# A change to a kernel

A Trainium2 kernel in raw Bass. Each change is traced through the code before it is run; then its result is given, and at the end why.

## The inputs

From the reference program:

~~~python
D_MODEL = 1024
BATCH = 1
SEQ = 512
DEPTH = 1
CHUNK = 64
Q_BLOCK = 128
N_HEADS = 8
HEAD_DIM = 64
ATTN_WIDTH = N_HEADS * 2 * HEAD_DIM
POOL_WINDOWS = (2, 4, 8, 16)
POOL_GROUP = 128
N_POOL_GROUPS = len(POOL_WINDOWS)
POOL_WIDTH = N_POOL_GROUPS * POOL_GROUP
IN_WIDTH = 3 * ATTN_WIDTH + POOL_WIDTH
N_BRANCHES = 2
N_BUCKETS = 32
MAX_DISTANCE = 128
MEM_LEN = 256
X_HEADS = 4
X_HEAD_DIM = D_MODEL // X_HEADS
N_EXPERTS = 32
TOP_K = 4
D_FF = D_MODEL
SWIGLU_ALPHA = 1.702
SWIGLU_LIMIT = 7.0
MOE_BLOCK = 128
EPS = 1e-6
kernel_name = "hybrid_diffattn_pool_moe_chunk_causal"
_drawn_inputs = setup_inputs
def setup_inputs(seed: int = 0) -> dict:
    key = jax.random.key(seed)
    ks = iter(jax.random.split(key, 40))
    L = DEPTH
    f32 = jnp.float32
    def nrm(shape, scale):
        return jax.random.normal(next(ks), shape, f32) * scale
    def gain(shape):
        return 1.0 + nrm(shape, 0.05)
    return {
        "x": nrm((BATCH, SEQ, D_MODEL), 1.0),
        "mem": nrm((BATCH, MEM_LEN, D_MODEL), 1.0),
        "norm_mix_g": gain((L, D_MODEL)),
        "w_in": nrm((L, D_MODEL, IN_WIDTH), D_MODEL ** -0.5),
        "lambda_q1": nrm((L, HEAD_DIM), 0.1),
        "lambda_k1": nrm((L, HEAD_DIM), 0.1),
        "lambda_q2": nrm((L, HEAD_DIM), 0.1),
        "lambda_k2": nrm((L, HEAD_DIM), 0.1),
        "rel_bias": nrm((N_BUCKETS, N_HEADS), 0.5),
        "subln_g": gain((L, 2 * HEAD_DIM)),
        "w_attn_up": nrm((L, ATTN_WIDTH, D_MODEL), ATTN_WIDTH ** -0.5),
        "pool_mix": nrm((L, N_POOL_GROUPS, POOL_GROUP, POOL_GROUP), POOL_GROUP ** -0.5),
        "pool_scale": 1.0 + nrm((L, POOL_WIDTH), 0.1),
        "w_pool_up": nrm((L, POOL_WIDTH, D_MODEL), POOL_WIDTH ** -0.5),
        "w_gate": nrm((L, D_MODEL, N_BRANCHES * D_MODEL), D_MODEL ** -0.5),
        "b_gate": nrm((L, N_BRANCHES * D_MODEL), 0.1),
        "w_out": nrm((L, D_MODEL, D_MODEL), D_MODEL ** -0.5),
        "norm_x_g": gain((L, D_MODEL)),
        "norm_mem_g": gain((L, D_MODEL)),
        "w_xq": nrm((L, D_MODEL, D_MODEL), D_MODEL ** -0.5),
        "w_xkv": nrm((L, D_MODEL, 2 * D_MODEL), D_MODEL ** -0.5),
        "w_xo": nrm((L, D_MODEL, D_MODEL), D_MODEL ** -0.5),
        "norm_ffn_g": gain((L, D_MODEL)),
        "w_router": nrm((L, D_MODEL, N_EXPERTS), D_MODEL ** -0.5),
        "b_router": nrm((L, N_EXPERTS), 0.01),
        "w_gu": nrm((L, N_EXPERTS, D_MODEL, 2 * D_FF), D_MODEL ** -0.5),
        "b_gu": nrm((L, N_EXPERTS, 2 * D_FF), 0.01),
        "w_down": nrm((L, N_EXPERTS, D_FF, D_MODEL), D_FF ** -0.5),
        "b_down": nrm((L, N_EXPERTS, D_MODEL), 0.01),
        "final_norm_g": gain((D_MODEL,)),
    }
def setup_inputs(seed=0):
    import zlib
    import numpy as np
    out = dict(_drawn_inputs(seed))
    spreads = {}
    factors = {'norm_x_g': 4.396, 'b_gu': 8.0, 'b_down': 8.0}
    for name, (base, spread) in spreads.items():
        noise = np.random.default_rng([zlib.crc32(name.encode()), seed]).standard_normal(out[name].shape)
        drawn = base * np.exp(spread * noise) if base else spread * noise
        out[name] = __import__('jax').numpy.asarray(drawn.astype(out[name].dtype))
    for name, factor in factors.items():
        out[name] = (out[name] * factor).astype(out[name].dtype)
    return out
~~~

## The kernel

This version passes the check below. Parts that the changes do not touch are left out, as marked.

~~~python
import math
from contextlib import ExitStack
import concourse.bass as bass
from concourse import mybir
from concourse.alu_op_type import AluOpType as ALU
F32 = mybir.dt.float32
F32R = mybir.dt.float32r
BF16 = mybir.dt.bfloat16
I32 = mybir.dt.int32
U32 = mybir.dt.uint32
ACT = mybir.ActivationFunctionType
AX = mybir.AxisListType
P = 128
D = 1024
KT = D // P
T = 512
TT = T // P
# ... lines 18 to 22 left out
MEM = 256
XH = 4
E = 32
TOPK = 4
CAP = 96
# ... lines 28 to 34 stand in the diff
LAM_INIT = 0.8 - 0.6 * math.exp(0.0)
RELW = 640
NEG = -1e30
LIMIT = 7.0
ALPHA = 1.702
RING = 4
# ... lines 41 to 43 left out
QTS = (0, 3, 1, 2)
UW = 2048
# ... lines 46 to 56 left out
        self.name, self.c, self.index = name, c, index
        self.first_unit, self.units = first_unit, units
        self.end_unit = first_unit + units
        self.emptier = emptier
        self.emptied = order + 1
        self.bank = 4 * (index % 2)
def plan_chunks():
    chunks, unit, emptied = [], 0, {"act": 0, "dve": 0, "fill": 0}
    for name, n, units, emptier in GROUPS:
        for _ in range(n):
# ... lines 67 to 71 left out
CHUNKS, DENSE_UNITS = plan_chunks()
assert DENSE_UNITS % RING == 0
OF = {name: [c for c in CHUNKS if c.name == name] for name, *_ in GROUPS}
FILL = OF["q"][1:] + OF["k"][1:] + OF["v"][1:] + OF["g0"]
TILE_MMS = 3 * KT
CHUNK_MMS = 4 * TILE_MMS
# ... lines 78 to 102 left out
    at = 0
# ... lines 104 to 108 left out
def build(nc, A, out):
    with ExitStack() as ctx:
        def at(name, kb, shape, dt=F32):
            return nc.alloc_sbuf_tensor_at(name, shape, dt, offset=SB0 + int(kb * KB))
# ... lines 113 to 121 left out
        def sem(name):
            return ctx.enter_context(nc.semaphore(name))
# ... lines 124 to 126 left out
        whi = at("whi", 32, [P, RING, UW], F32R)
        wlo = at("wlo", 64, [P, RING, UW], F32R)
# ... lines 129 to 136 left out
        hxThi = at("hxThi", 96, [P, KT, T], F32R)
        hxTlo = at("hxTlo", 112, [P, KT, T], F32R)
        oThi = at("oThi", 96, [P, KT, T], F32R)
        oTlo = at("oTlo", 112, [P, KT, T], F32R)
        hfa = at("hfa", 136, [P, 2, D])
        hf_tile = [hfa[:, t % 2, :] for t in range(TT)]
        xT = at("xT", 152, [P, 2, KT, P])
# ... lines 144 to 151 left out
        X = at("X", 160, [P, TT, D])
        kxT = at("kxT", 128, [P, KT, MEM])
        vx = at("vx", 136, [P, MEM // P, D])
# ... lines 155 to 163 left out
        mixlo = at("mixlo", 192, [P, 4, T], F32R)
        mem_raw = at("mem_raw", 176, [P, MEM // P, D])
        mThi = at("mThi", 160, [P, KT, MEM], F32R)
        mTlo = at("mTlo", 168, [P, KT, MEM], F32R)
# ... lines 168 to 179 stand in the diff
        xg = at("xg", 96, [CAP, D])
        xhi = at("xhi", 100, [P, KT, P], F32R)
        xlo = at("xlo", 104, [P, KT, P], F32R)
        glu = at("glu", 108, [CAP, D])
# ... lines 184 to 193 left out
        ident = small("ident", [P, P])
# ... lines 195 to 198 left out
        stat = small("stat", [P, 5, 4])
# ... lines 200 to 208 left out
        xst = small("xst", [P, 4, 4])
# ... lines 210 to 237 left out
        logit = later("logit", [P, TT, E])
        top8 = later("top8", [P, TT, 8])
# ... lines 240 to 249 left out
        nth = later("nth", [P, TT, E])
# ... lines 251 to 276 left out
        brt = at("brt", 149, [P, E])
# ... lines 278 to 285 left out
        ps = ctx.enter_context(nc.psum_tensor("ps", [P, 8, 512], F32))
# ... lines 287 to 291 left out
        hi_done, lo_done, unit_used = sem("hi_done"), sem("lo_done"), sem("unit_used")
        act_emptied, dve_emptied = sem("act_emptied"), sem("dve_emptied")
# ... lines 294 to 300 left out
        sq_done, norm_ready, turned, turn_hi, turn_lo = (
            sem(n) for n in ("sq_done", "norm_ready", "turned", "turn_hi", "turn_lo"))
# ... lines 303 to 314 left out
        tile_filled, tile_emptied, gate0_ready = sem("tile_filled"), sem("tile_emptied"), sem("gate0_ready")
        rel_negated = sem("rel_negated")
        merged_f, merged_h, merged_l = sem("merged_f"), sem("merged_h"), sem("merged_l")
        xl_ps, xneg, xexp, xp_ready, xpT_ps, xpT_ready, xo_ps, xo_hi, xo_lo = (
            sem(n) for n in ("xl_ps", "xneg", "xexp", "xp_ready", "xpT_ps", "xpT_ready", "xo_ps", "xo_hi", "xo_lo"))
        bias3_ready, hf_ready, hf_stored, xT_ps, xT_ready, xT_half = (
            sem(n) for n in ("bias3_ready", "hf_ready", "hf_stored", "xT_ps", "xT_ready", "xT_half"))
        cap_ready, flat_part, table_step = sem("cap_ready"), sem("flat_part"), sem("table_step")
        x_summed, ffn_mean, ffn_rstd, wr_scaled = (sem(n) for n in ("x_summed", "ffn_mean", "ffn_rstd", "wr_scaled"))
        rl_ps, top_sub, top_exp, chosen_ready, rank_ps, count_ps, dest_ready, ctl_ready = (
            sem(n) for n in ("rl_ps", "top_sub", "top_exp", "chosen_ready", "rank_ps", "count_ps", "dest_ready",
                             "ctl_ready"))
# ... lines 327 to 333 stand in the diff
            sem(n) for n in ("idx_copied", "gathered", "x_turned", "x_hi", "x_ready"))
        pads_zeroed = sem("pads_zeroed")
        order_ready, shift_ready, low_zeroed = sem("order_ready"), sem("shift_ready"), sem("low_zeroed")
# ... lines 337 to 348 left out
        NORM_X, NORM_MEM, NORM_HX, NORM_FFN, NORM_OUT = range(5)
        SQ_BEFORE = {NORM_X: 0, NORM_MEM: TT, NORM_HX: TT + 2, NORM_FFN: 2 * TT + 2}
        W = {"q": (A["w_in"][0], 0), "k": (A["w_in"][0], D), "v": (A["w_in"][0], 2 * D), "u": (A["w_in"][0], 3 * D),
# ... lines 352 to 362 left out
        def _(sp):
            for t in range(TT):
                sp.dma_start(x_raw[:, t, :], A["x"][0, t * P:(t + 1) * P, :]).then_inc(x_in[t], 16)
            def dense_unit(u):
                ch, half = UNITS[u]
                w, col = W[ch.name]
# ... lines 369 to 371 left out
                dst = raw[:, u % RING, :].rearrange("p (k n) -> p k n", k=4)
# ... lines 373 to 428 left out
        def _(pool):
# ... lines 430 to 493 left out
            pool.wait_ge(mix_lo, 4)
            pool.wait_ge(mix_hi, 4)
            for t in range(MEM // P):
# ... lines 497 to 503 stand in the diff
            pool.wait_ge(xo_ps, 2 * XH)
            pool.dma_start(gain_ffn[:, :], A["norm_ffn_g"][0:1, :].broadcast_to([P, D])).then_inc(gains_in, 16)
            pool.wait_ge(bias3_ready, 1)
            pool.dma_start(brt[:, :], A["b_router"][0:1, :].broadcast_to([P, E])).then_inc(gains_in, 16)
# ... lines 508 to 676 left out
        def _(act):
# ... lines 678 to 684 left out
            def prep_to(end):
                while prepared[0] < min(end, DENSE_UNITS + RING):
                    prep(prepared[0])
                    prepared[0] += 1
# ... lines 689 to 698 left out
            def read_chunk(ch, tile, last=4, extra=None, held_back=0):
                act.wait_ge(unit_used, ch.end_unit)
                if extra:
                    act.wait_ge(*extra)
                for i in range(last):
                    ins = tile(i, ps[:, ch.bank + i, :])
                ins.then_inc(act_emptied, 1)
                prep_to(ch.end_unit + RING - held_back)
# ... lines 707 to 747 left out
            for it in range(STEPS + 4):
# ... lines 749 to 763 left out
                if it < STEPS:
                    n = P * (QTS[it % TT] + 1)
                    act.wait_ge(z_ready, 2 * it + 2)
                    for m in range(2):
                        s.activation(zexp[:, it % 2, m, 0:n], zexp[:, it % 2, m, 0:n], ACT.Exp, scale=-1.0,
                                     bias=att[:, it % 8, m:m + 1], accum_out=att[:, it % 8, 4 + m:5 + m]
# ... lines 770 to 799 left out
            def gate1_evac(ch):
                read_chunk(ch, lambda i, b: s.activation(
                    gate1[:, 4 * ch.c + i, :], b, ACT.Sigmoid,
                    bias=vecT[:, bg + 8 + 4 * ch.c + i:bg + 8 + 4 * ch.c + i + 1]))
            gate1_evac(OF["g1"][0])
            mg = vec_column("norm_mem_g")
            for k in range(KT):
                act.wait_ge(turned, KT + k // 2 * 2 + 2)
                s.activation(mThi[:, k, :], ps[:, OF["mt"][0].bank + k // 2, k % 2 * MEM:(k % 2 + 1) * MEM], ACT.Copy,
                             scale=vecT[:, mg + k:mg + k + 1]).then_inc(turn_hi, 1)
            gate1_evac(OF["g1"][1])
            for ch in OF["yb"]:
                act.wait_ge(dve_emptied, ch.emptied)
                prep_to(ch.end_unit + RING)
            for k in range(KT):
                act.wait_ge(merged_f, k + 1)
                s.activation(mergedhi[:, k, :], branch[:, k, :], ACT.Copy).then_inc(merged_h, 1)
            for ch in OF["xk"]:
                read_chunk(ch, lambda i, b: s.activation(kxT[:, 4 * ch.c + i, :], b[:, 0:MEM], ACT.Copy),
                           extra=(merged_l, KT))
            for ch in OF["xv"]:
                read_chunk(ch, lambda i, b: s.activation(vx[:, i, ch.c * 512:ch.c * 512 + 512], b, ACT.Copy), last=2)
            for half in range(2):
                act.wait_ge(dve_emptied, OF["out"][half].emptied)
                squares(NORM_HX, (2 * half, 2 * half + 1), lambda t: X[:, t, :], junk_x[:, :])
                if half == 0:
# ... lines 826 to 842 stand in the diff
                    h, qt = st // TT, st % TT
# ... lines 844 to 856 stand in the diff
                s.activation(junk_ffn[:, :], X[:, t, :], ACT.Square, accum_out=stat[:, NORM_FFN, t:t + 1]
                             ).then_inc(sq_done, 1)
            def store_hf(t):
                act.wait_ge(hf_ready, t + 1)
                act.dma_start(hf_rows[t * P:(t + 1) * P, :], hf_tile[t]).then_inc(hf_stored, 16)
            def store_residual(t):
                act.dma_start(moe_rows[t * P:(t + 1) * P, :], X[:, t, :]).then_inc(rows_filled, 16)
            def turned_x(t, banks=2):
                act.wait_ge(xT_ps, t + 1)
# ... lines 866 to 890 stand in the diff
            s.activation(gatew[:, :], gatew[:, :], ACT.Exp).then_inc(top_exp, 1)
            def hi(m, raw_value, used_value):
                act.wait_ge(raw_landed[m % RAWS], raw_value)
                if used_value is not None:
                    act.wait_ge(unit_used, used_value)
                s.activation(his[m % DEPTH], raws[m % RAWS], ACT.Copy).then_inc(hi_done, 1)
# ... lines 897 to 899 left out
            def x_part(i1):
                act.wait_ge(x_turned, i1)
                s.activation(xhi[:, :, 0:CAP], ps[:, 6:8, :].rearrange("p b (k n) -> p (b k) n", n=P)[:, :, 0:CAP], ACT.Copy
                             ).then_inc(x_hi, 1)
            def x_part_light(i1):
                act.wait_ge(x_turned, i1)
                s.activation(xhl[:, :, 0:SLOTS_L], ps[:, 6:8, :].rearrange("p b (k n) -> p (b k) n", n=P)[:, :, 0:SLOTS_L],
                             ACT.Copy).then_inc(x_hi, 1)
# ... lines 908 to 921 left out
            def weigh(i1, used_value):
                act.wait_ge(ycur_ready, i1)
                act.wait_ge(unit_used, used_value)
                s.activation(ybuf[:, :], ps[0:CAP, 4:6, :].rearrange("p b n -> p (b n)"), ACT.Copy,
                             scale=ycur[:, 1:2].bitcast(F32)).then_inc(y_copied, 1)
            def weigh_light(i1, lights):
                act.wait_ge(ycur_ready, i1)
                act.wait_ge(y_shifted, lights)
                s.activation(ybuf[0:SLOTS_L, :], ps[0:SLOTS_L, 4:6, :].rearrange("p b n -> p (b n)"), ACT.Copy,
                             scale=ycur[0:SLOTS_L, 1:2].bitcast(F32)).then_inc(y_copied, 1)
# ... lines 932 to 1013 left out
        def _(dve):
# ... lines 1015 to 1017 left out
            def link(ins):
                links[0] += 1
                ins.then_inc(chain, 1)
                dve.wait_ge(chain, links[0])
            def prep_to(end):
                while prepared[0] < min(end, DENSE_UNITS + RING):
                    u = prepared[0]
                    dve.wait_ge(hi_done, u + 1)
                    v_.tensor_tensor(wlo[:, u % RING, :], raw[:, u % RING, :], whi[:, u % RING, :].bitcast(F32),
                                     ALU.subtract).then_inc(lo_done, 1)
                    prepared[0] += 1
# ... lines 1029 to 1169 left out
            for ch in OF["yb"]:
# ... lines 1171 to 1176 left out
                dve.wait_ge(dve_emptied, ch.emptied)
                prep_to(ch.end_unit + RING)
                for i in range(4):
                    k = 4 * ch.c + i
                    v_.tensor_tensor(branch[:, k, :], branch[:, k, :], gate1[:, k, :], ALU.add).then_inc(merged_f, 1)
            for k in range(KT):
                dve.wait_ge(merged_h, k + 1)
                v_.tensor_tensor(mergedlo[:, k, :], branch[:, k, :], mergedhi[:, k, :].bitcast(F32),
                                 ALU.subtract).then_inc(merged_l, 1)
            prep_to(OF["xv"][-1].end_unit + RING)
            dve.wait_ge(x_again, 16)
            def residual(half, ch, first_done, count):
                if half == 0:
                    dve.wait_ge(first_done, count)
                else:
                    dve.wait_ge(unit_used, ch.end_unit)
                for i in range(2):
                    x = X[:, 2 * half + i, :]
                    ins = v_.tensor_tensor(x, ps[:, ch.bank + 2 * i:ch.bank + 2 * i + 2, :].rearrange(
                        "p b n -> p (b n)"), x, ALU.add)
                ins.then_inc(dve_emptied, 1)
            for half in range(2):
                residual(half, OF["out"][half], out_first, 1)
                norm(NORM_HX, (2 * half, 2 * half + 1), lambda t: xn[:, t, :], lambda t: X[:, t, :])
# ... lines 1201 to 1227 stand in the diff
            link(v_.tensor_tensor(braw[:, :], braw[:, :], btmp[:, :], ALU.subtract))
            link(v_.tensor_copy(btmp[:, :], braw[:, :]))
# ... lines 1230 to 1243 stand in the diff
                if t >= 2:
# ... lines 1245 to 1262 stand in the diff
                                 ALU.subtract).then_inc(lo_done, 1)
            def x_part(i1):
                dve.wait_ge(x_hi, i1)
                v_.tensor_tensor(xlo[:, :, 0:CAP], ps[:, 6:8, :].rearrange("p b (k n) -> p (b k) n", n=P)[:, :, 0:CAP],
                                 xhi[:, :, 0:CAP].bitcast(F32), ALU.subtract).then_inc(x_ready, 1)
            def x_part_light(i1):
                dve.wait_ge(x_hi, i1)
                v_.tensor_tensor(xhl[:, :, SLOTS_L:], ps[:, 6:8, :].rearrange("p b (k n) -> p (b k) n", n=P)[:, :, 0:SLOTS_L],
                                 xhl[:, :, 0:SLOTS_L].bitcast(F32), ALU.subtract).then_inc(x_ready, 1)
            def a_part(i1):
                dve.wait_ge(a_hi, i1)
                v_.tensor_tensor(alo[:, :, 0:CAP], ps[:, 6:8, :].rearrange("p b (k n) -> p (b k) n", n=P)[:, :, 0:CAP],
                                 ahi[:, :, 0:CAP].bitcast(F32), ALU.subtract).then_inc(a_ready, 1)
            def a_part_light(i1):
                dve.wait_ge(a_hi, i1)
                v_.tensor_tensor(ahl[:, :, SLOTS_L:], ps[:, 6:8, :].rearrange("p b (k n) -> p (b k) n", n=P)[:, :, 0:SLOTS_L],
                                 ahl[:, :, 0:SLOTS_L].bitcast(F32), ALU.subtract).then_inc(a_ready, 1)
            def gate(i1, used_value, between=None):
                dve.wait_ge(unit_used, used_value)
# ... lines 1282 to 1285 left out
            def every_second(banks):
                return banks.rearrange("p b n -> p (b n)").rearrange("p (j q k) -> p j k q", j=4, k=2)
            def in_turn(rows):
                return rows.rearrange("p (j k q) -> p j k q", j=4, k=2)
            def gate_rows(i1, n, between=None):
# ... lines 1291 to 1293 left out
                                 ALU.max).then_inc(gu_read, 1)
                if between is not None:
                    between()
                dve.wait_ge(gu_read, i1)
# ... lines 1298 to 1327 stand in the diff
            dve.wait_ge(rank_ps, 1)
            link(v_.tensor_copy(rank[:, :, :], ps[:, 1, 0:TT * E].rearrange("p (t e) -> p t e", t=TT)))
            def first_select(e, t):
                v_.tensor_scalar(first_sel[:, e, t, :], iota_s[:, :], rank[:, t, e:e + 1], chosen[:, t, e:e + 1],
                                 ALU.is_equal, ALU.mult).then_inc(first_sel_ready, 1)
            def first_index(e, bank):
                dve.wait_ge(first_ps, e + 1)
                v_.tensor_copy(first_idx[:, e:e + 1], ps[0:CAP, bank, 0:1]).then_inc(first_ready, 1)
# ... lines 1336 to 1343 left out
            v_.tensor_tensor(gw, top8[:, :, 0:TOPK], top8[:, :, 0:1].broadcast_to([P, TT, TOPK]),
                             ALU.subtract).then_inc(top_sub, 1)
# ... lines 1346 to 1498 left out
        def _(pe):
            t_ = nc.tensor
            def split_product(dst, first, second, start, stop):
                t_.matmul(dst, first[0], second[0], start=start, stop=False)
                t_.matmul(dst, first[0], second[1], start=False, stop=False)
                return t_.matmul(dst, first[1], second[0], start=False, stop=stop)
            def free_banks(ch):
                if ch.name == "ya":
                    pe.wait_ge(av_read, STEPS)
                    pe.wait_ge(tile_emptied, 4 * len(FILL))
                elif ch.index >= 2:
                    old = CHUNKS[ch.index - 2]
                    pe.wait_ge(act_emptied if old.emptier == "act" else dve_emptied, old.emptied)
            def dense(ch, act_hi, act_lo, feature_major, ready=None, n=T, tiles=4):
                free_banks(ch)
                kts = 4 * ch.units
                for half in range(ch.units):
                    u = ch.first_unit + half
                    if ready:
                        pe.wait_ge(ready[0], ready[1][half])
                    pe.wait_ge(lo_done, u + 1)
                    for kk in range(4):
                        k = 4 * half + kk
                        for i in range(tiles):
                            if feature_major:
                                col = kk * 512 + i * P
                                first = (whi[:, u % RING, col:col + P], wlo[:, u % RING, col:col + P])
                                second = (act_hi[:, k, 0:n], act_lo[:, k, 0:n])
                                dst = ps[:, ch.bank + i, 0:n]
                            else:
                                first = (act_hi[:, k, i * P:(i + 1) * P], act_lo[:, k, i * P:(i + 1) * P])
                                second = (whi[:, u % RING, kk * 512:kk * 512 + 512],
                                          wlo[:, u % RING, kk * 512:kk * 512 + 512])
                                dst = ps[:, ch.bank + i, :]
                            mm = split_product(dst, first, second, k == 0, k == kts - 1)
                    mm.then_inc(unit_used, 1)
# ... lines 1535 to 1635 left out
            def turn_head(h):
# ... lines 1637 to 1639 left out
                for q in range(TT):
                    tr = t_.transpose(ps[:, 5, q * P:(q + 1) * P], qa[:, h, q * P:(q + 1) * P], ident[:, :])
                tr.then_inc(aT_ps, 1)
            for it in range(STEPS + 2):
# ... lines 1644 to 1648 left out
                if 0 <= st < STEPS:
# ... lines 1650 to 1652 left out
                    for kb in range(QTS[st % TT] + 1):
                        tr = t_.transpose(ps[:, 2, kb * P:(kb + 1) * P], wts[:, st % 2, kb * P:(kb + 1) * P],
# ... lines 1655 to 1657 left out
                if 0 <= st < STEPS:
# ... lines 1659 to 1664 left out
                    qt = QTS[st % TT]
# ... lines 1666 to 1677 left out
            for t in range(MEM // P):
                pe.wait_ge(norm_ready, TT + t + 1)
                for k in range(KT):
                    tr = t_.transpose(ps[:, mt.bank + k // 2, k % 2 * MEM + t * P:k % 2 * MEM + (t + 1) * P],
                                      mem_raw[:, t, k * P:(k + 1) * P], ident[:, :])
                    if t == MEM // P - 1:
                        tr.then_inc(turned, 1)
            dense(OF["g1"][1], hThi, hTlo, True)
            pe.wait_ge(mix_lo, 4)
            for ch in OF["yb"]:
                dense(ch, mixhi, mixlo, True)
            for ch in OF["xk"]:
                dense(ch, mThi, mTlo, True, n=MEM)
            for ch in OF["xv"]:
                dense(ch, mThi, mTlo, False, tiles=MEM // P)
            pe.wait_ge(merged_l, KT)
# ... lines 1694 to 1709 stand in the diff
                if it + 1 < XH * TT:
                    cross_logits(it + 1)
# ... lines 1712 to 1722 stand in the diff
                    h = st // TT
                    pe.wait_ge(xpT_ready, st + 1)
                    for j in range(2):
                        if h >= 1:
# ... lines 1727 to 1761 stand in the diff
                for k in range(KT):
# ... lines 1763 to 1793 stand in the diff
                for b in range(t):
                    t_.matmul(ps[:, 1, t * E:(t + 1) * E], ones[:, :], chosenb[:, b, :], start=b == 0, stop=False)
                mm = t_.matmul(ps[:, 1, t * E:(t + 1) * E], lower[:, :], chosenb[:, t, :], start=t == 0, stop=True)
            mm.then_inc(rank_ps, 1)
            def first_slots(e, bank):
                for t in range(TT):
                    pe.wait_ge(first_sel_ready, TT * e + t + 1)
                    mm = t_.matmul(ps[0:CAP, bank, 0:1], first_sel[:, e, t, :], tokf[:, t:t + 1], start=t == 0,
# ... lines 1802 to 1808 left out
            def turn_x(i1, free=None):
# ... lines 1810 to 1812 left out
                for k in range(KT):
                    tr = t_.transpose(ps[:, 6 + k // 4, k % 4 * P:k % 4 * P + CAP], xg[:, k * P:(k + 1) * P],
                                      ident[0:CAP, 0:CAP])
                tr.then_inc(x_turned, 1)
            def turn_a(i1, free):
                pe.wait_ge(hid_ready, i1)
                pe.wait_ge(x_ready, free)
                for k in range(KT):
                    tr = t_.transpose(ps[:, 6 + k // 4, k % 4 * P:k % 4 * P + CAP], hid[:, k * P:(k + 1) * P],
# ... lines 1822 to 1984 left out
~~~

## The check

Each version is built for the chip and then run in the instruction-level simulator with its race detector on. The run must end, and the outputs must be finite and agree with the reference within bounds. A version can fail by a data race, a semaphore race, a deadlock, NaN or inf, wrong values, a read of memory that it has not written, or a refusal by the build. The simulator fills memory that was never written with NaN and refuses most reads of bytes that still belong to an earlier tile.

## Change 1, to the kernel above

~~~diff
--- before.py
+++ after.py
@@ -28,7 +28,14 @@
 SLOTS_L = 64
 HEAVY = 17
 LOWER = slice(SLOTS_L, P)
-LOGITS = (0, 0, 1, 2)
+LOGITS = (0, 2, 4, 6)
+XO_PREPS = (2, 4, 8, 10)
+CROSS_FILLS = tuple(16 * min(it + 1, 6) + 4 * min(max(it - 8, 0), 3) + 4 * min(max(it - 12, 0), 3)
+                    + 12 * min(max(it - 16, 0), 1) for it in range(18))
+CROSS_LOGITS = tuple(1 if st > 8 and st % 2 else 4 for st in range(XH * TT))
+XO_FIRST = ([(k, t) for k in range(6) for t in (0, 1)] + [(k, t) for t in (2, 3) for k in range(6)]
+            + [(k, t) for k in (6, 7) for t in range(TT)])
+CROSS_TURNS = tuple(3 if st > 8 and st % 2 else 5 for st in range(XH * TT))
 EXTRA = 25
 BLOCKS = E + EXTRA + 1
 EPS = 1e-6
@@ -168,12 +175,12 @@
         zeros = at("zeros", 200, [P, D])
         junk_mem = at("junk_mem", 200, [P, D])
         junk_x = at("junk_x", 200, [P, D])
-        qxT = at("qxT", 176, [P, KT, T])
+        qxT = at("qxT", 144, [P, KT, T])
         pT = at("pT", 192, [P, 2, 2, T])
         ex = at("ex", 200, [P, 4, MEM])
-        braw = at("braw", 144, [96, 3 * D])
+        braw = at("braw", 182, [96, 3 * D])
         bias3 = at("bias3", 176, [96, 3 * D], BF16)
-        btmp = at("btmp", 184, [96, 3 * D], BF16)
+        btmp = at("btmp", 194, [96, 3 * D], BF16)
         junk_ffn = at("junk_ffn", 192, [P, D])
         gain_ffn = at("gain_ffn", 128, [P, D])
         gain_out = at("gain_out", 196, [P, D])
@@ -327,7 +334,7 @@
         table_zeroed, table_filled, table_in = sem("table_zeroed"), sem("table_filled"), sem("table_in")
         late_const = sem("late_const")
         out_mean, out_rstd = sem("out_mean"), sem("out_rstd")
-        out_first, xo_first, xo_third = sem("out_first"), sem("xo_first"), sem("xo_third")
+        out_first, xo_tiled = sem("out_first"), sem("xo_tiled")
         first_sel_ready, first_ps, first_ready = sem("first_sel_ready"), sem("first_ps"), sem("first_ready")
         zeros_ready = sem("zeros_ready")
         idx_copied, gathered, x_turned, x_hi, x_ready = (
@@ -497,7 +504,6 @@
                 pool.dma_start(mem_raw[:, t, :], A["mem"][0, t * P:(t + 1) * P, :]).then_inc(mem_in, 16)
             pool.wait_ge(unit_used, OF["xv"][-1].end_unit)
             pool.dma_start(X[:, :, :], A["x"][0].rearrange("(t p) d -> p t d", p=P)).then_inc(x_again, 16)
-            pool.wait_ge(turned, 3 * KT)
             for n in range(3):
                 pool.dma_start(braw[E * n:E * n + E, 0:2 * D], A["b_gu"][0]).then_inc(braw_in, 16)
                 pool.dma_start(braw[E * n:E * n + E, 2 * D:3 * D], A["b_down"][0]).then_inc(braw_in, 16)
@@ -826,17 +832,20 @@
                     prep_to(OF["out"][-1].end_unit + RING - 1)
             turn_evac(2, OF["xq"][0].bank, hxThi, vec_column("norm_x_g"))
             prep_to(OF["out"][-1].end_unit + RING)
-            for ch in OF["xq"]:
-                read_chunk(ch, lambda i, b: s.activation(qxT[:, 4 * ch.c + i, :], b, ACT.Copy, scale=MEM ** -0.5),
-                           held_back=2 * ch.c)
+            read_chunk(OF["xq"][0], lambda i, b: s.activation(qxT[:, i, :], b, ACT.Copy, scale=MEM ** -0.5),
+                       held_back=RING)
+            def read_second_q(i):
+                return s.activation(qxT[:, 4 + i, :], ps[:, OF["xq"][1].bank + i, :], ACT.Copy, scale=MEM ** -0.5)
             def cross_out(h):
                 for j in range(2):
                     act.wait_ge(xo_ps, 2 * h + j + 1)
-                    s.activation(oThi[:, 2 * h + j, :], ps[:, 4 + j, :], ACT.Copy).then_inc(xo_hi, 1)
+                    s.activation(oThi[:, 2 * h + j, :], ps[:, 6 + j, :], ACT.Copy).then_inc(xo_hi, 1)
+            xo_unit = OF["xo"][0].first_unit
+            act.wait_ge(bias3_ready, 1)
             for it in range(XH * TT + 1):
                 if it < XH * TT:
                     act.wait_ge(xneg, it + 1)
-                    s.activation(ex[:, it % 4, :], ps[:, it % 2, 0:MEM], ACT.Exp, bias=xst[:, it % 4, 0:1],
+                    s.activation(ex[:, it % 4, :], ps[:, CROSS_LOGITS[it], 0:MEM], ACT.Exp, bias=xst[:, it % 4, 0:1],
                                  accum_out=xst[:, it % 4, 1:2]).then_inc(xexp, 1)
                 st = it - 1
                 if 0 <= st < XH * TT:
@@ -844,13 +853,20 @@
                     act.wait_ge(xpT_ps, st + 1)
                     if h >= 2:
                         act.wait_ge(xo_ps, 2 * (h - 1))
-                    s.activation(pT[:, h % 2, :, qt * P:(qt + 1) * P], ps[:, 2 + st % 2, 0:MEM].rearrange(
+                    s.activation(pT[:, h % 2, :, qt * P:(qt + 1) * P], ps[:, CROSS_TURNS[st], 0:MEM].rearrange(
                         "p (k q) -> p k q", k=2), ACT.Copy).then_inc(xpT_ready, 1)
-                if st % TT == TT - 1 and st >= TT:
+                if it == 6:
+                    act.wait_ge(unit_used, OF["xq"][1].end_unit)
+                    read_second_q(0).then_inc(tile_emptied, 1)
+                    read_second_q(1).then_inc(tile_emptied, 1)
+                if it == 7:
+                    read_second_q(2)
+                    read_second_q(3).then_inc(act_emptied, 1)
+                if st % TT == 2 and st > TT:
                     cross_out(st // TT - 1)
+                if it in XO_PREPS:
+                    prep_to(xo_unit + XO_PREPS.index(it) + 1)
             cross_out(XH - 1)
-            prep_to(OF["xq"][-1].end_unit + RING)
-            act.wait_ge(bias3_ready, 1)
             def square_ffn(t):
                 act.wait_ge(x_summed, t + 1)
                 act.wait_ge(sq_done, SQ_BEFORE[NORM_FFN] + t)
@@ -866,25 +882,25 @@
                 if t >= 2:
                     act.wait_ge(rl_ps, t - 1)
                 s.activation(xT[:, t % 2, 0:4 * banks, :].rearrange("p k n -> p (k n)"),
-                             ps[:, 4 + 2 * (t % 2):4 + 2 * (t % 2) + banks, :].rearrange("p b n -> p (b n)"), ACT.Copy
-                             ).then_inc(xT_ready, 1)
+                             ps[:, 2 * t:2 * t + banks, :].rearrange("p b n -> p (b n)"), ACT.Copy).then_inc(xT_ready, 1)
+            prep_to(DENSE_UNITS + 2)
             square_ffn(0)
+            store_residual(0)
+            store_hf(0)
+            turned_x(0)
             square_ffn(1)
-            store_hf(0)
+            store_residual(1)
             store_hf(1)
-            store_residual(0)
-            store_residual(1)
-            turned_x(0)
             turned_x(1)
             square_ffn(2)
-            prep_to(DENSE_UNITS + 1)
+            store_residual(2)
             store_hf(2)
-            store_residual(2)
-            prep_to(DENSE_UNITS + RING)
+            turned_x(2)
+            prep_to(DENSE_UNITS + 3)
             square_ffn(3)
             store_residual(3)
-            turned_x(2)
             turned_x(3, 1)
+            prep_to(DENSE_UNITS + RING)
             store_hf(3)
             s.activation(shift[:, :], ident[:, SLOTS_L:], ACT.Copy).then_inc(shift_ready, 1)
             act.wait_ge(top_sub, 1)
@@ -1201,27 +1217,7 @@
                 if half == 0:
                     prep_to(OF["out"][-1].end_unit + RING - 1)
             turn_evac(2, OF["xq"][0].bank, hxThi, hxTlo, vec_column("norm_x_g"))
-            prep_to(OF["xq"][-1].end_unit + RING - 2)
-            def cross_out(h):
-                for j in range(2):
-                    dve.wait_ge(xo_hi, 2 * h + j + 1)
-                    v_.tensor_tensor(oTlo[:, 2 * h + j, :], ps[:, 4 + j, :], oThi[:, 2 * h + j, :].bitcast(F32),
-                                     ALU.subtract).then_inc(xo_lo, 1)
-            for it in range(XH * TT + 1):
-                if it < XH * TT:
-                    dve.wait_ge(xl_ps, it + 1)
-                    v_.tensor_reduce(xst[:, it % 4, 0:1], ps[:, it % 2, 0:MEM], AX.X, ALU.max, negate=True
-                                     ).then_inc(xneg, 1)
-                st = it - 1
-                if 0 <= st < XH * TT:
-                    dve.wait_ge(xexp, st + 1)
-                    link(v_.reciprocal(xst[:, st % 4, 2:3], xst[:, st % 4, 1:2]))
-                    v_.tensor_scalar(ex[:, st % 4, :], ex[:, st % 4, :], xst[:, st % 4, 2:3], None,
-                                     ALU.mult).then_inc(xp_ready, 1)
-                if st % TT == TT - 1 and st >= TT:
-                    cross_out(st // TT - 1)
-            cross_out(XH - 1)
-            prep_to(OF["xq"][-1].end_unit + RING)
+            prep_to(OF["xq"][-1].end_unit)
             dve.wait_ge(braw_in, 96)
             link(v_.tensor_copy(btmp[:, :], braw[:, :]))
             v_.tensor_copy(bias3[0:E, :], btmp[0:E, :])
@@ -1230,14 +1226,35 @@
             v_.tensor_copy(bias3[E:2 * E, :], btmp[E:2 * E, :])
             link(v_.tensor_tensor(braw[:, :], braw[:, :], btmp[:, :], ALU.subtract))
             v_.tensor_copy(bias3[2 * E:3 * E, :], braw[2 * E:3 * E, :]).then_inc(bias3_ready, 1)
+            xo_unit = OF["xo"][0].first_unit
+            def cross_out(h):
+                for j in range(2):
+                    dve.wait_ge(xo_hi, 2 * h + j + 1)
+                    v_.tensor_tensor(oTlo[:, 2 * h + j, :], ps[:, 6 + j, :], oThi[:, 2 * h + j, :].bitcast(F32),
+                                     ALU.subtract).then_inc(xo_lo, 1)
+            for it in range(XH * TT + 1):
+                if it < XH * TT:
+                    dve.wait_ge(xl_ps, it + 1)
+                    v_.tensor_reduce(xst[:, it % 4, 0:1], ps[:, CROSS_LOGITS[it], 0:MEM], AX.X, ALU.max, negate=True
+                                     ).then_inc(xneg, 1)
+                st = it - 1
+                if 0 <= st < XH * TT:
+                    dve.wait_ge(xexp, st + 1)
+                    link(v_.reciprocal(xst[:, st % 4, 2:3], xst[:, st % 4, 1:2]))
+                    v_.tensor_scalar(ex[:, st % 4, :], ex[:, st % 4, :], xst[:, st % 4, 2:3], None,
+                                     ALU.mult).then_inc(xp_ready, 1)
+                if st % TT == 2 and st > TT:
+                    cross_out(st // TT - 1)
+                if it in XO_PREPS:
+                    prep_to(xo_unit + XO_PREPS.index(it) + 1)
+            cross_out(XH - 1)
             dve.wait_ge(wr_in, 16)
             gain = vec_column("norm_ffn_g")
             v_.tensor_tensor(wr[:, :, :], wr[:, :, :], vecT[:, gain:gain + KT].unsqueeze(2).broadcast_to([P, KT, E]),
                              ALU.mult).then_inc(wr_scaled, 1)
             dve.wait_ge(gains_in, 32)
             def add_x(t):
-                bank = OF["xo"][t // 2].bank + 2 * (t % 2)
-                v_.tensor_tensor(X[:, t, :], ps[:, bank:bank + 2, :].rearrange("p b n -> p (b n)"), X[:, t, :], ALU.add
+                v_.tensor_tensor(X[:, t, :], ps[:, 2 * t:2 * t + 2, :].rearrange("p b n -> p (b n)"), X[:, t, :], ALU.add
                                  ).then_inc(x_summed, 1)
             def scale_hf(t):
                 dve.wait_ge(ffn_rstd, t + 1)
@@ -1245,18 +1262,24 @@
                     dve.wait_ge(hf_stored, 32)
                 v_.scalar_tensor_tensor(out=hf_tile[t], in0=X[:, t, :], scalar=stat[:, NORM_FFN, t:t + 1],
                                         in1=gain_ffn[:, :], op0=ALU.mult, op1=ALU.mult).then_inc(hf_ready, 1)
-            dve.wait_ge(xo_first, 1)
-            add_x(0)
-            add_x(1)
-            scale_hf(0)
-            scale_hf(1)
-            dve.wait_ge(xo_third, 1)
-            add_x(2)
-            scale_hf(2)
+            def router_logits(t):
+                dve.wait_ge(rl_ps, t + 1)
+                dve.wait_ge(ffn_rstd, t + 1)
+                link(v_.scalar_tensor_tensor(out=logit[:, t, :], in0=ps[:, LOGITS[t], t * E:(t + 1) * E],
+                                             scalar=stat[:, NORM_FFN, t:t + 1], in1=brt[:, :], op0=ALU.mult,
+                                             op1=ALU.add))
+                link(v_.max(top8[:, t, :], logit[:, t, :]))
+                link(v_.memset(top8[:, t, TOPK:], 3.0e38))
+                link(v_.match_replace(nth[:, t, :], top8[:, t, :], logit[:, t, :], -3.0e38))
             prep_to(DENSE_UNITS + 2)
+            for t in range(3):
+                dve.wait_ge(xo_tiled, t + 1)
+                add_x(t)
+                scale_hf(t)
+            router_logits(0)
+            router_logits(1)
             dve.wait_ge(unit_used, OF["xo"][-1].end_unit)
             add_x(3)
-            prep_to(DENSE_UNITS + 3)
             def lo(m, hi_value):
                 dve.wait_ge(hi_done, hi_value)
                 v_.tensor_tensor(los[m % DEPTH], raws[m % RAWS], his[m % DEPTH].bitcast(F32),
@@ -1298,30 +1321,11 @@
                 dve.wait_ge(sig_ready, i1)
                 v_.scalar_tensor_tensor(out=hid[0:n, :], in0=lin[0:n, :], scalar=1.0, in1=sig[0:n, :], op0=ALU.add,
                                         op1=ALU.mult).then_inc(hid_ready, 1)
-            def router_logits(t):
-                link(v_.scalar_tensor_tensor(out=logit[:, t, :], in0=ps[:, LOGITS[t], t * E:(t + 1) * E],
-                                             scalar=stat[:, NORM_FFN, t:t + 1], in1=brt[:, :], op0=ALU.mult,
-                                             op1=ALU.add))
-                link(v_.max(top8[:, t, :], logit[:, t, :]))
-            def mark_chosen(t):
-                link(v_.match_replace(nth[:, t, :], top8[:, t, :], logit[:, t, :], -3.0e38))
-            dve.wait_ge(rl_ps, 2)
-            dve.wait_ge(ffn_rstd, 2)
-            router_logits(0)
-            router_logits(1)
+            router_logits(2)
             dve.wait_ge(xT_ps, TT)
             v_.tensor_copy(xT[:, 1, 4:, :].rearrange("p k n -> p (k n)"), ps[:, 7, :]).then_inc(xT_half, 1)
             scale_hf(3)
-            dve.wait_ge(rl_ps, 3)
-            router_logits(2)
-            link(v_.memset(top8[:, 0:3, TOPK:], 3.0e38))
-            mark_chosen(0)
-            mark_chosen(1)
-            mark_chosen(2)
-            dve.wait_ge(rl_ps, 4)
             router_logits(3)
-            link(v_.memset(top8[:, 3, TOPK:], 3.0e38))
-            mark_chosen(3)
             v_.tensor_tensor(chosenb[:, :, :], nth[:, :, :], logit[:, :, :], ALU.not_equal).then_inc(chosen_ready, 1)
             link(v_.tensor_tensor(chosen[:, :, :], nth[:, :, :], logit[:, :, :], ALU.not_equal))
             dve.wait_ge(late_const, 12)
@@ -1694,16 +1698,68 @@
             dense_by_tokens(OF["out"], mergedhi, mergedlo, out_first)
             pe.wait_ge(dve_emptied, OF["out"][0].emptied)
             turn(OF["xq"][0].bank, [xn[:, t, :] for t in range(TT)], norm_ready, TT + MEM // P, turned, (dve_emptied, OF["out"][1].emptied))
-            for ch in OF["xq"]:
-                dense(ch, hxThi, hxTlo, True, (turn_lo, (KT + KT // 2, 2 * KT)))
-            pe.wait_ge(act_emptied, OF["xq"][-1].emptied)
+            dense(OF["xq"][0], hxThi, hxTlo, True, (turn_lo, (KT + KT // 2, 2 * KT)))
+            pe.wait_ge(act_emptied, OF["xq"][0].emptied)
+            def xo_part(c, k, t):
+                u = OF["xo"][c].first_unit + k // 4
+                col = k % 4 * 512
+                return ((oThi[:, k, t * P:(t + 1) * P], oTlo[:, k, t * P:(t + 1) * P]),
+                        (whi[:, u % RING, col:col + 512], wlo[:, u % RING, col:col + 512]))
+            def cross_fill():
+                ch = OF["xq"][1]
+                free_banks(ch)
+                for k in range(KT):
+                    u, col = ch.first_unit + k // 4, k % 4 * 512
+                    if k % 4 == 0:
+                        pe.wait_ge(lo_done, u + 1)
+                    for i in range(4):
+                        first = (whi[:, u % RING, col + i * P:col + (i + 1) * P],
+                                 wlo[:, u % RING, col + i * P:col + (i + 1) * P])
+                        dst = ps[:, ch.bank + i, :]
+                        t_.matmul(dst, first[0], hxThi[:, k, :], start=k == 0, stop=False)
+                        yield
+                        t_.matmul(dst, first[0], hxTlo[:, k, :], start=False, stop=False)
+                        yield
+                        mm = t_.matmul(dst, first[1], hxThi[:, k, :], start=False, stop=k == KT - 1)
+                        if k % 4 == 3 and i == 3:
+                            mm.then_inc(unit_used, 1)
+                        yield
+                pe.wait_ge(act_emptied, ch.emptied)
+                for k, t in XO_FIRST:
+                    if t == 0 and k % 4 == 0:
+                        pe.wait_ge(lo_done, OF["xo"][0].first_unit + k // 4 + 1)
+                    if t == 0:
+                        pe.wait_ge(xo_lo, k + 1)
+                    if t == 2 and k == 0:
+                        pe.wait_ge(xexp, XH * TT)
+                    if t == 3 and k == 0:
+                        pe.wait_ge(xo_lo, 2 * XH - 1)
+                    first, second = xo_part(0, k, t)
+                    t_.matmul(ps[:, 2 * t, :], first[0], second[0], start=k == 0, stop=False)
+                    yield
+                    t_.matmul(ps[:, 2 * t, :], first[0], second[1], start=False, stop=False)
+                    yield
+                    mm = t_.matmul(ps[:, 2 * t, :], first[1], second[0], start=False, stop=k == KT - 1)
+                    if k % 4 == 3 and t == TT - 1:
+                        mm.then_inc(unit_used, 1)
+                    yield
+            cross_filler = cross_fill()
+            cross_issued = [0]
+            def cross_fill_to(count):
+                while cross_issued[0] < count:
+                    next(cross_filler)
+                    cross_issued[0] += 1
             def cross_logits(st):
                 h, qt = st // TT, st % TT
-                if st >= 2:
-                    pe.wait_ge(xexp, st - 1)
+                if st >= 1 and st != 9:
+                    pe.wait_ge(xexp, st if st < 9 else st - 1)
+                if st == 2 * TT:
+                    pe.wait_ge(tile_emptied, 4 * len(FILL) + 2)
+                if st == 9:
+                    pe.wait_ge(act_emptied, OF["xq"][1].emptied)
                 for j in range(2):
-                    mm = t_.matmul(ps[:, st % 2, 0:MEM], qxT[:, 2 * h + j, qt * P:(qt + 1) * P], kxT[:, 2 * h + j, :],
-                                   start=j == 0, stop=j == 1)
+                    mm = t_.matmul(ps[:, CROSS_LOGITS[st], 0:MEM], qxT[:, 2 * h + j, qt * P:(qt + 1) * P],
+                                   kxT[:, 2 * h + j, :], start=j == 0, stop=j == 1)
                 mm.then_inc(xl_ps, 1)
             cross_logits(0)
             for it in range(XH * TT + 2):
@@ -1712,11 +1768,10 @@
                 st = it - 1
                 if 0 <= st < XH * TT:
                     pe.wait_ge(xp_ready, st + 1)
-                    if st >= 2:
-                        pe.wait_ge(xpT_ready, st - 1)
+                    if st >= 1 and st != 9:
+                        pe.wait_ge(xpT_ready, st if st < 9 else st - 1)
                     for j in range(2):
-                        tr = t_.transpose(ps[:, 2 + st % 2, j * P:(j + 1) * P], ex[:, st % 4, j * P:(j + 1) * P],
-                                          ident[:, :])
+                        tr = t_.transpose(ps[:, CROSS_TURNS[st], j * P:(j + 1) * P], ex[:, st % 4, j * P:(j + 1) * P], ident[:, :])
                     tr.then_inc(xpT_ps, 1)
                 st = it - 2
                 if st >= 0 and st % TT == TT - 1:
@@ -1727,35 +1782,30 @@
                             pe.wait_ge(xo_lo, 2 * (h - 1) + j + 1)
                         for kb in range(MEM // P):
                             c = h * MEM + j * P
-                            mm = t_.matmul(ps[:, 4 + j, :], vx[:, kb, c:c + P], pT[:, h % 2, kb, :], start=kb == 0,
+                            mm = t_.matmul(ps[:, 6 + j, :], vx[:, kb, c:c + P], pT[:, h % 2, kb, :], start=kb == 0,
                                            stop=kb == 1)
                         mm.then_inc(xo_ps, 1)
-            pe.wait_ge(xo_lo, 2 * XH)
-            def xo_tile(t, frees):
-                ch = OF["xo"][t // 2]
-                for c in range(2):
-                    for j in range(2):
-                        u = OF["xo"][c].first_unit + j
-                        for kk in range(4):
-                            k = 4 * j + kk
-                            mm = split_product(
-                                ps[:, ch.bank + 2 * (t % 2) + c, :],
-                                (oThi[:, k, t * P:(t + 1) * P], oTlo[:, k, t * P:(t + 1) * P]),
-                                (whi[:, u % RING, kk * 512:kk * 512 + 512], wlo[:, u % RING, kk * 512:kk * 512 + 512]),
-                                k == 0, k == KT - 1)
-                        if frees:
-                            mm.then_inc(unit_used, 1)
-                return mm
+                cross_fill_to(CROSS_FILLS[it])
+            cross_fill_to(CHUNK_MMS + 3 * len(XO_FIRST))
+            def xo_second(t, ks):
+                for k in ks:
+                    if t == 0 and k % 4 == 0:
+                        pe.wait_ge(lo_done, OF["xo"][1].first_unit + k // 4 + 1)
+                    first, second = xo_part(1, k, t)
+                    mm = split_product(ps[:, 2 * t + 1, :], first, second, k == 0, k == KT - 1)
+                    if t == TT - 1 and k % 4 == 3:
+                        mm.then_inc(unit_used, 1)
+                if t < TT - 1:
+                    mm.then_inc(xo_tiled, 1)
             def turn_tile(t):
                 pe.wait_ge(x_summed, t + 1)
                 if t >= 2:
                     pe.wait_ge(xT_ready, t - 1)
                 for k in range(KT):
-                    tr = t_.transpose(ps[:, 4 + 2 * (t % 2) + k // 4, k % 4 * P:(k % 4 + 1) * P],
+                    tr = t_.transpose(ps[:, 2 * t + k // 4, k % 4 * P:(k % 4 + 1) * P],
                                       X[:, t, k * P:(k + 1) * P], ident[:, :])
                 tr.then_inc(xT_ps, 1)
             def tile_logits(t):
-                pe.wait_ge(x_summed, TT if LOGITS[t] >= 2 else 3)
                 pe.wait_ge(xT_ready, t + 1)
                 if t == TT - 1:
                     pe.wait_ge(xT_half, 1)
@@ -1763,31 +1813,21 @@
                     mm = t_.matmul(ps[:, LOGITS[t], t * E:(t + 1) * E], xT[:, t % 2, k, :], wr[:, k, :], start=k == 0,
                                    stop=k == KT - 1)
                 mm.then_inc(rl_ps, 1)
-            free_banks(OF["xo"][0])
-            for c in range(2):
-                for j in range(2):
-                    u = OF["xo"][c].first_unit + j
-                    pe.wait_ge(lo_done, u + 1)
-                    for kk in range(4):
-                        k = 4 * j + kk
-                        for t in range(2):
-                            mm = split_product(
-                                ps[:, OF["xo"][0].bank + 2 * t + c, :],
-                                (oThi[:, k, t * P:(t + 1) * P], oTlo[:, k, t * P:(t + 1) * P]),
-                                (whi[:, u % RING, kk * 512:kk * 512 + 512], wlo[:, u % RING, kk * 512:kk * 512 + 512]),
-                                k == 0, k == KT - 1)
-            mm.then_inc(xo_first, 1)
-            free_banks(OF["xo"][1])
-            xo_tile(2, False).then_inc(xo_third, 1)
+            pe.wait_ge(xpT_ready, XH * TT)
+            pe.wait_ge(xo_lo, 2 * XH)
+            xo_second(0, range(KT))
+            xo_second(1, range(KT))
             turn_tile(0)
+            xo_second(2, range(KT))
+            pe.wait_ge(wr_scaled, 1)
             turn_tile(1)
-            xo_tile(3, True)
-            pe.wait_ge(wr_scaled, 1)
+            tile_logits(0)
+            xo_second(3, range(KT // 2))
             turn_tile(2)
-            tile_logits(0)
             tile_logits(1)
+            xo_second(3, range(KT // 2, KT))
+            tile_logits(2)
             turn_tile(3)
-            tile_logits(2)
             tile_logits(3)
             pe.wait_ge(chosen_ready, 1)
             for t in range(TT):
~~~

### Trace

1. The diff, in order.
 - Constants: LOGITS (0,2,4,6), XO_PREPS, CROSS_FILLS, CROSS_LOGITS, XO_FIRST, CROSS_TURNS.
 - SBUF: qxT 176→144, braw 144→182, btmp 184→194.
 - Semaphores: `xo_first`, `xo_third` become `xo_tiled`.
 - Pool: the `turned` wait before the braw loads goes.
 - ACT: xq[1] is evacuated inside the cross loop, heads are read from banks 6,7, `bias3_ready` is waited early, the FFN tail is reordered.
 - DVE: bias3 moves before the cross loop, add_x uses banks 2t,2t+1, router_logits is per tile.
 - PE: `cross_fill` interleaves xq[1] and half of xo with the cross work, then `xo_second`, turns and logits.

2. SBUF spans in KiB. qxT is 8·512·4 B = 16: 144–160. vx ends at 144 and X starts at 160. braw is 12: 182–194. bias3 is 6: 176–182. btmp is 6: 194–200. ex is 200–204. pT 192–200 overlaps braw and btmp, but ACT writes pT only after `act.wait_ge(bias3_ready, 1)`, whose increment is on the last DVE instruction reading braw. brt at 149 and xT at 152 lie in qxT. The brt load follows `pool.wait_ge(xo_ps, 2 * XH)`, after every cross logit. xT is written after `xT_ps`. Both close.

3. Does the earlier braw load hit a live tile? It follows `unit_used` ≥ xv end. mem_raw (176–184) and mixlo (192–200) were last read by PE before that. branch and gate1 were finished too: xv[0] waits for xk[0] emptied, and that evacuation has `extra=(merged_l, KT)`. The addresses of xn, mixhi and the merged tiles are in left-out lines. The removed `turned` wait guarded 144–156, which fits xn being there, and qxT is written there only after PE's turns. No printed tile conflicts.

4. Which banks has xq[1]? Chunk banks alternate 0 and 4. The old `LOGITS` put tile 0 in bank 0 after x_summed 3, so xo[1] had bank 0; hence xq[0] has 4 and xq[1] has 0. The fill uses banks 0–3, logits 4, turns 5, heads 6,7. cross_logits(0) follows `act_emptied` of xq[0], and free_banks(xq[1]) waits for out[1]. xq[0]'s dense has already waited for turn_lo 16, so hxT is complete.

5. Fill counts. it=0: 16, it=2: 48 (first xq[1] unit used), it=5: 96 = CHUNK_MMS. it=6..8: 96. it=9,10,11: 100,104,108. it=12: 108. it=13,14,15: 112,116,120. it=16: 120; it=17: 132. After the loop 96+3·32 = 192, exactly the number of yields. XO_FIRST has 12+12+8 = 32 pairs, each t starting at k=0 and stopping at k=7. The `unit_used` increment at (3,3) comes after k 0..3 of all tiles, and the Trainium skill's TensorE page says matmuls complete in program order.

6. Does ACT at it=6 deadlock on `unit_used` for xq[1]? PE ends it=5 having issued 96. For that it needed xexp 6 and xpT_ready 4, both from ACT it≤5. Then ACT reads tiles 0,1 and 2,3 at it=7. cross_logits(8) (head 2, qxT 4,5) waits for tile_emptied +2; cross_logits(9) waits for act_emptied. PE it=7 needs only xexp 8, at ACT it=7's start. Closed.

7. Bank reuse by logits and turns. st≤8: bank 4 waits for xexp st. st=9: bank 1, freed by act_emptied. st=10: bank 4, last st=8, waits xexp 9. st=11: bank 1, waits xexp 10. Turns: st=9 uses bank 3, already freed by the wait in cross_logits(9) at it=8; st=10 waits xpT_ready 9 for bank 5. All close.

8. oThi/oTlo overlay hxThi/hxTlo, which the fill still reads. First cross_out is st=6, it=7, on ACT after the it=6 wait on xq[1]'s last unit. DVE's oTlo write waits for xo_hi, so it is ordered behind too. cross_out(0..2) fall at it=7,11,15; PE writes heads 0..3 at it=5,9,13,17, each waiting on xo_lo of the prior head. pT slot reuse at st=8 waits xo_ps 2, at st=12 xo_ps 4: met.

9. xo first half. At it=9 k=0,1 need xo_lo 1,2 (DVE it=7); at it=13 k=2,3 need 3,4 (it=11); at it=17 k=4,5 need 5,6 (it=15). Banks 0 and 2 are apart from 1,3,4,5. t=2 (bank 4) waits xexp 16; t=3 (bank 6) waits xo_lo 7. xo_second takes 1,3,5,7 after xpT_ready 16 and xo_lo 8. Preparations at it=2,4 reuse xq[0]'s slots 0,1, at it=8,10 xq[1]'s slots, all used by then; DVE's matching prep waits for ACT's, which needs only DVE work earlier in the same iteration.

10. Tail, for deadlock. ACT and DVE `prep_to(DENSE_UNITS + 2)` need only xo[0]'s units. PE issues xo_second(0), (1), turn 0, then (2), turn 1, logits 0, half of (3), turn 2, logits 1. DVE sums 0,1,2 on xo_tiled 1,2,3, then needs rl_ps 2. PE's path to that needs x_summed 3 and xT_ready 2, both available. ACT's square 3 needs x_summed 4, which DVE gives after `unit_used` at xo's end. turned_x(2) needs rl_ps 1; turned_x(3) rl_ps 2. xT_half needs xT_ps 4. scale_hf(2) waits hf_stored 32 before store 2 is issued, so only stores 0 and 1 can meet it. No cycle.

11. Tail banks. turn_tile(t) overwrites 2t,2t+1 after x_summed t+1. Logits in bank 2t follow xT_ready t+1, so ACT has read them. Tile 3's bank 7 is read by DVE, guarded by xT_half. Rank uses bank 1 after chosen_ready, behind all four router_logits. The xT slot 1 copy follows rl_ps 2.

12. router_logits(t) memsets top8[:, t, 4:] after a linked max, then a linked match_replace; values match the old form. brt is covered by gains_in 32. DVE's `prep_to(DENSE_UNITS + 3)` is gone. The old version still lacked unit +3, so a later prep in left-out lines must exist; prep_to loops from `prepared` and covers both.

13. `bias3_ready` no longer means that the cross phase ended. The one printed DMA behind it on Pool, brt, also sits behind xo_ps 8. Other users would be in left-out lines.

14. Nothing found fails. The riskiest new access is ACT writing oThi over hxThi while xq[1] is interleaved; `act.wait_ge(unit_used, OF["xq"][1].end_unit)` at it=6 closes it. Remaining doubt is unprinted placements and waits. Forecast: it passes.

Verdict before the run: it passes the check (chance of passing: 84 in 100).

### Result

The version passed the check. It also gave the right result on a Trainium2 chip.

## Why change 1 passed

A near version was refused by the build:

~~~text
IndexError: slice (Some(1), Some(9), Some(4)) for dimension 1 is out of range [0, 8] for [128, 8, 512]
  line 2016, in kernel: build(nc, handles, out)
  line 678, in build: @block.scalar
  line 890, in _: turned_x(1)
  line 881, in turned_x: ps[:, t:t + 4 * banks:4, :], ACT.Copy).then_inc(xT_ready, 1)
~~~

From that version to this one (the hunks that bear on the fault; 9 others are left out):

~~~diff
--- before.py
+++ after.py
@@ -878,6 +882,6 @@
                 if t >= 2:
                     act.wait_ge(rl_ps, t - 1)
-                s.activation(xT[:, t % 2, 0:4 * banks, :].rearrange("p (b k) n -> p b (k n)", b=banks),
-                             ps[:, t:t + 4 * banks:4, :], ACT.Copy).then_inc(xT_ready, 1)
+                s.activation(xT[:, t % 2, 0:4 * banks, :].rearrange("p k n -> p (k n)"),
+                             ps[:, 2 * t:2 * t + banks, :].rearrange("p b n -> p (b n)"), ACT.Copy).then_inc(xT_ready, 1)
             prep_to(DENSE_UNITS + 2)
             square_ffn(0)
@@ -1251,6 +1255,6 @@
             dve.wait_ge(gains_in, 32)
             def add_x(t):
-                x = X[:, t, :].rearrange("p (b n) -> p b n", b=2)
-                v_.tensor_tensor(x, ps[:, t:t + 5:4, :], x, ALU.add).then_inc(x_summed, 1)
+                v_.tensor_tensor(X[:, t, :], ps[:, 2 * t:2 * t + 2, :].rearrange("p b n -> p (b n)"), X[:, t, :], ALU.add
+                                 ).then_inc(x_summed, 1)
             def scale_hf(t):
                 dve.wait_ge(ffn_rstd, t + 1)
@@ -1788,5 +1793,5 @@
                         pe.wait_ge(lo_done, OF["xo"][1].first_unit + k // 4 + 1)
                     first, second = xo_part(1, k, t)
-                    mm = split_product(ps[:, 4 + t, :], first, second, k == 0, k == KT - 1)
+                    mm = split_product(ps[:, 2 * t + 1, :], first, second, k == 0, k == KT - 1)
                     if t == TT - 1 and k % 4 == 3:
                         mm.then_inc(unit_used, 1)
@@ -1798,5 +1803,5 @@
                     pe.wait_ge(xT_ready, t - 1)
                 for k in range(KT):
-                    tr = t_.transpose(ps[:, t + 4 * (k // 4), k % 4 * P:(k % 4 + 1) * P],
+                    tr = t_.transpose(ps[:, 2 * t + k // 4, k % 4 * P:(k % 4 + 1) * P],
                                       X[:, t, k * P:(k + 1) * P], ident[:, :])
                 tr.then_inc(xT_ps, 1)
~~~

The place most easily broken is the PSUM layout of the token tiles. The near version kept a tile's two 512-column halves four banks apart, and ACT read them with `ps[:, t:t + 4 * banks:4, :]`. For t=0 this is 0:8:4, which builds. For `turned_x(1)` it is 1:9:4: only banks 1 and 5 are selected, but the stop 9 exceeds 8, and the build refuses it. The rule comes from the message: a slice's stop must not exceed 8 here, whatever the step.

This version puts the halves in adjacent banks: `ps[:, 2 * t:2 * t + banks, :]` gives 0:2, 2:4, 4:6, and 6:7 for t=3 with `banks=1`. `add_x` ends at 8 for t=3. `turn_tile` and `xo_second` follow the same layout.

The new layout moves the early half of xo to banks 0, 2, 4 and 6, of which 4 and 6 serve the cross phase. `pe.wait_ge(xexp, XH * TT)` and `pe.wait_ge(xo_lo, 2 * XH - 1)` hold those two back, and `pe.wait_ge(xo_lo, 2 * XH)` does so for bank 7. The run refused at the build shows nothing about these waits.

The trace in hindsight. Steps 7, 9 and 11 decided it by closing bank reuse and the new layout; none tested the slice stops, which end at 8 or below.
Step 6, "PE it=7 needs only xexp 8": it also waits for the two extra `tile_emptied`, xp_ready 7 and xpT_ready 6, all met.
Step 9, "At it=9 k=0,1": the count goes from 96 to 100, so it=9 issues only k=0; k=1 starts at it=10. Likewise "at it=13 k=2,3": k=3 starts at it=14.
Step 3 rested on left-out addresses and guessed at xn; step 12 inferred a later prep. Steps 3, 12 and 13 named open doubts, and the pass settles them for the checker, as the right chip result does for that run.

To carry over. When PSUM tiles are laid out with a computed bank slice, evaluate start and stop for every t, since this builder refuses a stop above 8 even where the step skips past it. Then check that each bank the new layout takes over is held back until its last cross-phase reader is done.
